# Two-layer trunk: forgetting attention plus retention, then gated three-branch attention

A Trainium2 kernel in Tile, and a series of changes to it. Each change is traced through the code, then its result is given.

`Feed` holds 608 projection steps in a list. `load` brings each weight chunk in by DMA, `split` cuts it into a high part `wh` and a low part `wl`, and each step issues three TensorE matmuls for one `k` slice into a PSUM bank, with a `done` callback on the last slice. The attention code is written between calls of `feed.run(n)`, so the counts fix where each projection stands in code order relative to the code that writes its input and reads its output. ScalarE does the exponentials and most copies, VectorE reads PSUM and does the reductions, and GpSimd takes elementwise work in SBUF. The scheduler tracks reads and writes of tiles in code order and places all semaphores; tiles of one tag share the slots of their pool.

## The inputs

The reference program's inputs, by name, type and shape:

~~~text
x: float32 [1, 256, 1024]
even_norm_g: float32 [1, 1024]
even_w_in: float32 [1, 1024, 4104]
even_b_f: float32 [1, 8]
even_gn_g: float32 [1, 512]
even_w_out: float32 [1, 1024, 1024]
odd_norm_g: float32 [1, 1024]
odd_w_in: float32 [1, 1024, 3632]
odd_b_gate: float32 [1, 48]
odd_pe_k: float32 [1, 32, 64]
odd_pe_v: float32 [1, 32, 64]
odd_wk1: float32 [1, 2048, 256]
odd_wk2: float32 [1, 256, 64]
odd_wv1: float32 [1, 2048, 256]
odd_wv2: float32 [1, 256, 64]
odd_w_out: float32 [1, 1024, 1024]
final_g: float32 [1024]
~~~

## The kernel

This version passes the check below.

~~~python
import math
from contextlib import ExitStack
import numpy as np
import concourse.bass as bass
import concourse.tile as tile
from concourse import mybir
from concourse._compat import with_exitstack
F32 = mybir.dt.float32
F32R = mybir.dt.float32r
BF = mybir.dt.bfloat16
AF = mybir.ActivationFunctionType
OP = mybir.AluOpType
PS = bass.MemoryType.PSUM
P = 128
D = 1024
S = 256
KT = D // P
BIG = 1.0e30
_C = {}
_n = 0
for _name, _w in (("U", 512), ("onehot", 8), ("mask", 384), ("ident", 128), ("bones", 128),
                  ("T0", 272), ("T1A", 272), ("T1B", 256), ("rowm", 1), ("qs", 8), ("zm", 128)):
    _C[_name] = (_n, _n + _w)
    _n += _w
NCONST = _n
NEARLY = _C["T0"][0]
WMAX = 280
WARM = 24
EARLY = 4
CMP_LATE = 1
MANUAL = 0
FR = (2, 3, 3, 8, 3)
RR = (2, 0, 9)
NR = (5, 3, 1, 3, 2, 2)
FS = (2, 1)
HID = (8, 8, 2)
N0 = (4, 0, 8, 0, 0, 10)
LEAD = 24
E = dict(whi="AAAA", wlo="VVVV", xhi="AAAAAAAA", x0hi="AVAVAVAV", w0hi="AAAV", xb="G", sq="A", acc="G", yhi="A", ylo="G", yb="G", sz="G",
         q2h="AA", q2l="GG", a0="A", a1="V", ac="V", norm="GGGG", pn="G", kh="AA", kl="VV", ab="VVVV", pT="A", cs="GG", xg="AAAAAAAA")
FIN = (("V", 0, 1), ("G", 1, 1), ("V", 2, 2), ("G", 4, 1), ("V", 5, 3))
@with_exitstack
def trunk_kernel(ctx: ExitStack, tc: tile.TileContext, a: dict):
    nc = tc.nc
    V, A, G, T = nc.vector, nc.scalar, nc.gpsimd, nc.tensor
    cp = ctx.enter_context(tc.tile_pool(name="cp", bufs=1))
    stp = ctx.enter_context(tc.tile_pool(name="stp", bufs=3))
    whp = ctx.enter_context(tc.tile_pool(name="whp", bufs=3))
    wlp = ctx.enter_context(tc.tile_pool(name="wlp", bufs=3))
    wk = ctx.enter_context(tc.tile_pool(name="wk", bufs=2))
    ps_p = ctx.enter_context(tc.tile_pool(name="ps_p", bufs=2, space=PS))
    ps_s = ctx.enter_context(tc.tile_pool(name="ps_s", bufs=3, space=PS))
    ps_t = ctx.enter_context(tc.tile_pool(name="ps_t", bufs=2, space=PS))
    ps_o = ctx.enter_context(tc.tile_pool(name="ps_o", bufs=1, space=PS))
    if MANUAL:
        ctx.enter_context(tc.manual_schedule(engines={mybir.EngineType.PE}))
    def bank(kind, name):
        pool, tag = {"p": (ps_p, "pp"), "s": (ps_s, "ps"), "t": (ps_t, "pt"), "o": (ps_o, "po")}[kind]
        return pool.tile([P, 512], F32, tag=tag, name=name)
    A.preload_act_table_set("natural_log_exp_and_others")
    xT = cp.tile([P, KT, S], F32, name="xT")
    gv = cp.tile([P, 28], F32, name="gv")
    cst = cp.tile([P, NCONST], F32, name="cst")
    bias = cp.tile([P, 56], F32, name="bias")
    def C(name, lo=0, hi=None):
        b, e = _C[name]
        return cst[:, b + lo:(e if hi is None else b + hi)]
    ident, bones = C("ident"), C("bones")
    ones = cp.tile([P, P], F32, name="ones")
    G.memset(ones, 1.0)
    eps = cp.tile([P, 2], F32, name="eps")
    V.memset(eps[:, 0:1], 1e-6)
    V.memset(eps[:, 1:2], 1e-5)
    def copy(e, o, x):
        if e == "A":
            A.activation(o, x, AF.Copy)
        elif e == "V":
            V.tensor_copy(o, x)
        else:
            G.tensor_scalar(o, x, 1.0, 1.0, op0=OP.mult, op1=OP.mult)
    def binary(e, o, x, y, op):
        (V if e == "V" else G).tensor_tensor(o, x, y, op=op)
    def scale(e, o, x, c):
        if e == "A":
            A.activation(o, x, AF.Copy, scale=c)
        else:
            (V if e == "V" else G).tensor_scalar(o, x, c, 1.0, op0=OP.mult, op1=OP.mult)
    class Split:
        def __init__(s, name, tag):
            s.h = cp.tile([P, KT, S], F32R, tag=tag + "h", name=name + "h")
            s.l = cp.tile([P, KT, S], F32R, tag=tag + "l", name=name + "l")
            s.b = cp.tile([P, KT, S], BF, tag=tag + "b", name=name + "b")
        def put_scaled(s, k, x, g, e="xhi"):
            scale(E[e][k], s.h[:, k], x, g)
            V.scalar_tensor_tensor(s.l[:, k], x, g, s.h[:, k].bitcast(F32), op0=OP.mult, op1=OP.subtract)
            copy(E["xb"], s.b[:, k], s.h[:, k].bitcast(F32))
        def put(s, k, y):
            copy(E["yhi"], s.h[:, k], y)
            binary(E["ylo"], s.l[:, k], y, s.h[:, k].bitcast(F32), OP.subtract)
            copy(E["yb"], s.b[:, k], s.h[:, k].bitcast(F32))
    class Feed:
        def __init__(s):
            s.steps, s.chunks, s.at = [], [], 0
            s.loaded = s.cut = 0
        def chunk(s, ap, n, units, order=None):
            c = dict(ap=ap, n=n, start=len(s.steps), st=None, w=None)
            s.chunks.append(c)
            fns = [u(c) for u in units]
            for i, k in (order or [(i, k) for i in range(len(units)) for k in range(KT)]):
                s.steps.append(lambda f=fns[i], k=k: f(k))
        def load(s, parts=1, between=None):
            c = s.chunks[s.loaded]
            n = c["n"]
            c["st"] = stp.tile([P, KT, WMAX], F32, tag="stage", name=f"st{s.loaded}")
            q = KT // parts
            for i in range(parts):
                nc.sync.dma_start(c["st"][:, q * i:q * i + q, :n], c["ap"][:, q * i:q * i + q, :])
                if between:
                    between(i)
            s.loaded += 1
        def split(s):
            i, q = divmod(s.cut, 4)
            c = s.chunks[i]
            n, st = c["n"], c["st"]
            if q == 0:
                c["w"] = (whp.tile([P, KT, WMAX], F32R, tag="wh", name=f"wh{i}"),
                          wlp.tile([P, KT, WMAX], BF, tag="wl", name=f"wl{i}"))
            wh, wl = c["w"]
            k = slice(2 * q, 2 * q + 2)
            copy(E["whi" if i else "w0hi"][q], wh[:, k, :n], st[:, k, :n])
            binary(E["wlo"][q], wl[:, k, :n], st[:, k, :n], wh[:, k, :n].bitcast(F32), OP.subtract)
            s.cut += 1
            if q == 3 and s.loaded < len(s.chunks):
                s.load()
        def due(s):
            i, q = divmod(s.cut, 4)
            return i < s.loaded and s.at >= s.chunks[i]["start"] - LEAD + 4 * q
        def run(s, n=1):
            for _ in range(n):
                if s.due():
                    s.split()
                s.steps[s.at]()
                s.at += 1
    feed = Feed()
    def mtile(col, x, kind, name, done):
        def make(c):
            o = []
            def step(k):
                wh, wl = c["w"]
                if k == 0:
                    o.append(bank(kind, "pp_" + name))
                p = o[0][:, :S]
                cs = slice(col * P, col * P + P)
                T.matmul(p, wh[:, k, cs], x.h[:, k], start=(k == 0), stop=False)
                T.matmul(p, wh[:, k, cs], x.l[:, k], start=False, stop=False)
                T.matmul(p, wl[:, k, cs], x.b[:, k], start=False, stop=(k == KT - 1))
                if k == KT - 1:
                    done(p)
            return step
        return make
    def vtile(tt, x, kind, name, done):
        def make(c):
            o = []
            def step(k):
                wh, wl = c["w"]
                n = c["n"]
                if k == 0:
                    o.append(bank(kind, "pp_" + name))
                p = o[0][:, :n]
                ts = slice(tt * P, tt * P + P)
                T.matmul(p, x.h[:, k, ts], wh[:, k, :n], start=(k == 0), stop=False)
                T.matmul(p, x.l[:, k, ts], wh[:, k, :n], start=False, stop=False)
                T.matmul(p, x.b[:, k, ts], wl[:, k, :n], start=False, stop=(k == KT - 1))
                if k == KT - 1:
                    done(p)
            return step
        return make
    class Norm:
        def __init__(s, name, last=None):
            s.name, s.last, s.tail = name, last, None
            s.acc = cp.tile([P, S], F32, tag="nacc", name="acc_" + name)
        def add(s, k, x):
            if k == 0:
                A.activation(s.acc, x, AF.Square)
            else:
                sq = wk.tile([P, S], F32, tag="sq", name=f"sq_{s.name}{k}")
                if E["sq"] == "A":
                    A.activation(sq, x, AF.Square)
                else:
                    binary(E["sq"], sq, x, x, OP.mult)
                if k == s.last:
                    s.tail = sq
                else:
                    binary(E["acc"], s.acc, s.acc, sq, OP.add)
        def rsqrt(s, p, o):
            A.activation(o, p, AF.Ln, scale=1.0 / D, bias=eps[:, 0:1])
            A.activation(o, o, AF.Exp, scale=-0.5)
        def row(s):
            p = bank("t", "pn_" + s.name)
            T.matmul(p[:, :S], ones, s.acc, start=True, stop=s.tail is None)
            if s.tail is not None:
                T.matmul(p[:, :S], ones, s.tail, start=False, stop=True)
            s.R = cp.tile([P, S], F32, tag="R", name="R_" + s.name)
            s.rsqrt(p[:, :S], s.R)
        def col(s):
            p = bank("t", "pc_" + s.name)
            for tt in range(2):
                T.matmul(p[:, tt:tt + 1], s.acc[:, tt * P:tt * P + P], ones[:, 0:1], start=True, stop=True)
            s.r = cp.tile([P, 2], F32, tag="rc", bufs=2, name="r_" + s.name)
            s.rsqrt(p[:, :2], s.r)
    def sigmoid_(o, x):
        A.activation(o, x, AF.Exp, scale=-1.0)
        A.activation(o, o, AF.Ln, bias=1.0)
        A.activation(o, o, AF.Exp, scale=-1.0)
    SZ = {}
    def z_done(n, key):
        def done(p):
            z = wk.tile([P, S], F32, tag="z", name=f"z{key}")
            V.tensor_tensor(z, p, n.R, op=OP.mult)
            sz = wk.tile([P, S], F32, tag="sz", bufs=3, name=f"sz{key}")
            sigmoid_(sz, z)
            binary(E["sz"], sz, sz, z, OP.mult)
            SZ[key] = sz
        return done
    x0, y0 = Split("x0", "x"), Split("y0", "y")
    n0, n1, n2 = Norm("n0"), Norm("n1"), Norm("n2", KT - 1)
    vt = cp.tile([P, 2, 1024], F32, tag="vt_ab", name="vt")
    fl = cp.tile([P, 2, 8], F32, name="fl")
    Q, K = {}, {}
    def v0_done(c, tt):
        def done(p):
            if c == 0:
                held.append(p)
                return
            if c == 1:
                if tt == 0:
                    n0.col()
                    n0.row()
                    for i in range(2):
                        scaled(0, i, held[i])
            scaled(c, tt, p)
        return done
    held = []
    def scaled(c, tt, p):
        r = n0.r[:, tt:tt + 1]
        d = vt[:, tt, c * 256:c * 256 + 256]
        A.activation(d, p[:, :256], AF.Copy, scale=r)
        if c == 0:
            V.scalar_tensor_tensor(fl[:, tt], p[:, 256:264], r, bias[:, :8], op0=OP.mult, op1=OP.add)
            if tt == 1:
                forget()
        if c == FS[0] and tt == FS[1]:
            forget_sum()
        if c >= 2:
            d3 = d.rearrange("p (h e) -> p h e", h=4)
            mu = wk.tile([P, 4], F32, tag="mu", name=f"mu{c}{tt}")
            V.tensor_reduce(out=mu, in_=d3, op=OP.add, axis=mybir.AxisListType.X)
            V.tensor_scalar(mu, mu, -1.0 / 64, None, op0=OP.mult)
            V.tensor_tensor(d3, d3, mu.unsqueeze(2).to_broadcast([P, 4, 64]), op=OP.add)
    sp = cp.tile([P, 2, 104], F32, name="sp")
    CC = cp.tile([104, S], F32R, name="CC")
    sel = cp.tile([104, 8, P], F32R, tag="sel_vs", name="sel")
    def forget():
        V.memset(sp, 0.0)
        e = cp.tile([P, 2, 8], F32, name="spe")
        A.activation(e, fl, AF.Abs)
        A.activation(e, e, AF.Exp, scale=-1.0)
        A.activation(e, e, AF.Ln, bias=1.0)
        ng = cp.tile([P, 2, 8], F32, name="spn")
        V.tensor_scalar(ng, fl, 0.0, -1.0, op0=OP.min, op1=OP.mult)
        V.tensor_tensor(sp[:, :, 0:8], ng, e, op=OP.add)
        for i in (32, 64, 96):
            V.tensor_copy(sp[:, :, i:i + 8], sp[:, :, 0:8])
        V.tensor_copy(sel, C("onehot")[:104].unsqueeze(2).to_broadcast([104, 8, P]))
    def forget_sum():
        pc = bank("t", "pcs")
        for tt in range(2):
            T.matmul(pc[:104, :S], sp[:, tt], C("U", tt * S, tt * S + S), start=(tt == 0), stop=(tt == 1))
        A.activation(CC, pc[:104, :S], AF.Copy)
        for i in (32, 96):
            V.tensor_tensor(CC[i:i + 8], pc[i:i + 8, :S], CC[i:i + 8].bitcast(F32), op=OP.subtract)
    feed.chunk(a["w0v0"], 264, [vtile(tt, x0, "p", f"v0_0{tt}", v0_done(0, tt)) for tt in range(2)],
               [(tt, k) for k in range(KT) for tt in range(2)])
    for c in range(1, 4):
        feed.chunk(a["w0c"][c - 1], 256, [vtile(tt, x0, "s" if c == 1 else "p", f"v0_{c}{tt}", v0_done(c, tt)) for tt in range(2)])
    def q0_done(t):
        def done(p):
            Q[t] = wk.tile([P, S], F32, tag="q", name=f"q0_{t}")
            if t < 4:
                V.scalar_tensor_tensor(Q[t], p, 0.125, n0.R, op0=OP.mult, op1=OP.mult)
            else:
                V.tensor_tensor(Q[t], p, n0.R, op=OP.mult)
        return done
    def k0_done(t):
        def done(p):
            K[t] = wk.tile([P, S], F32, tag="q2", name=f"k0_{t}")
            V.tensor_tensor(K[t], p, n0.R, op=OP.mult)
        return done
    mt = []
    for t in range(9):
        if t < 8:
            mt += [("q", t, q0_done(t)), ("k", t, k0_done(t))]
        if t:
            mt.append(("z", t - 1, z_done(n0, (0, t - 1))))
    for i in range(12):
        feed.chunk(a["w0c"][3 + i], 256, [mtile(c, x0, "p", f"{nm}0_{t}", d) for c, (nm, t, d) in enumerate(mt[2 * i:2 * i + 2])])
    L0_HEAD = 4 * 16 + 16
    x1 = Split("x1", "x")
    def o0_done(m):
        def done(p):
            V.tensor_tensor(xT[:, m], p, xT[:, m], op=OP.add)
            x1.put_scaled(m, xT[:, m], gv[:, 8 + m:9 + m])
            n1.add(m, xT[:, m])
        return done
    def out_chunks(w, y, done, nm, wide, early):
        units = []
        for m in range(8):
            units.append(mtile(m % 2, y, "p" if m < 2 or m >= wide else "s", f"{nm}{m}", done(m)))
        start = len(feed.steps)
        for c in range(4):
            feed.chunk(w[c], 256, units[2 * c:2 * c + 2])
        st = feed.steps[start:]
        step = lambda m, k: st[m * 8 + k]
        order = [(m, k) for m in range(wide) for k in range(early)]
        order += [(m, k) for k in range(early, 8) for m in range(wide)]
        order += [(m, k) for m in range(wide, 8) for k in range(8)]
        feed.steps[start:] = [step(m, k) for m, k in order]
        for c in range(4):
            feed.chunks[-4 + c]["start"] = start + min(i for i, (m, k) in enumerate(order) if m // 2 == c)
    out_chunks(a["w0o"], y0, o0_done, "o0_", 4, 7)
    ab = cp.tile([P, 2, 16, 4, 16], F32, tag="vt_ab", name="ab")
    pe = cp.tile([P, 2, 2, 16], F32, name="pe")
    w2k = cp.tile([P, 2, 64], F32, name="w2k")
    w2v = cp.tile([P, 2, P], F32, name="w2v")
    def c_done(kv, u):
        def done(p):
            if kv == 0 and u == 1:
                n1.row()
                n1.col()
                V.memset(ab[:, :, :, :, 15:16], 0.0)
                build(0, 0, held[2])
            build(kv, u, p)
        return done
    def c00_done(p):
        held.append(p)
    def build(kv, u, p):
        kc = wk.tile([P, S], F32, tag="kc", name=f"kc{kv}{u}")
        V.tensor_tensor(kc, p, n1.R, op=OP.mult)
        kc4 = kc.rearrange("p (b j r) -> p b j r", j=8, r=2)
        for gi in range(2):
            gr = slice(64 * gi, 64 * gi + 64)
            for par in range(2):
                for jh in range(2):
                    binary(E["ab"][2 * gi + par],
                           ab[64 * par:64 * par + 64, kv, 8 * jh:8 * jh + 8, 2 * u + gi, 0:15],
                           kc4[gr, jh:jh + 15, :, par].rearrange("p c j -> p j c"),
                           pe[gr, kv, par, 8 * jh:8 * jh + 8].unsqueeze(2).to_broadcast([64, 8, 15]), OP.add)
    KH = cp.tile([P, 4, 528], F32R, tag="kh", name="KH")
    KL = cp.tile([P, 4, 528], F32R, tag="kl", name="KL")
    def split_keys(kf, u, c0, n, alt):
        for gi in range(2):
            r, o = slice(64 * gi, 64 * gi + 64), slice(64 - 64 * gi, 128 - 64 * gi)
            cs = slice(c0, c0 + n)
            g = 2 * u + gi
            copy(E["kh"][0], KH[r, g, cs], kf[r])
            copy(E["kh"][1], KH[o, g, cs], kf[r])
            binary(E["kl"][0], KL[r, g, cs], kf[r], KH[r, g, cs].bitcast(F32), OP.subtract)
            binary(E["kl"][1], KL[o, g, cs], kf[r], KH[r, g, cs].bitcast(F32), OP.subtract)
    def ks_done(win, u):
        def done(p):
            kf = wk.tile([P, S], F32, tag="kc", name=f"kf{win}{u}")
            if win:
                V.tensor_tensor(kf[:, 0:128], p[:, 128:256], n1.R[:, 128:256], op=OP.mult)
                V.tensor_tensor(kf[:, 128:256], p[:, 0:128], n1.R[:, 0:128], op=OP.mult)
            else:
                V.tensor_tensor(kf, p, n1.R, op=OP.mult)
            split_keys(kf, u, 0 if win else 272, S, win)
        return done
    vs = cp.tile([P, 2, 512], F32, tag="sel_vs", name="vs")
    gate = cp.tile([P, 2, 48], F32, name="gate")
    def v1_done(c, tt):
        def done(p):
            r = n1.r[:, tt:tt + 1]
            A.activation(vs[:, tt, c * 256:c * 256 + 256], p[:, :256], AF.Copy, scale=r)
            gs = slice(c * 24, c * 24 + 24)
            V.scalar_tensor_tensor(gate[:, tt, gs], p[:, 256:280], r, bias[:, 8 + c * 24:32 + c * 24], op0=OP.mult, op1=OP.add)
            if tt == 1:
                sigmoid_(gate[:, :, gs], gate[:, :, gs])
                g0 = gate[:, 0, gs].rearrange("p (h b) -> p h b", b=3)[:, :, 0]
                V.tensor_scalar(g0, g0, C("rowm"), None, op0=OP.mult)
        return done
    feed.chunk(a["w1c"][0], 256, [mtile(0, x1, "s", "kc0", c00_done), mtile(1, x1, "s", "kc1", c_done(0, 1))],
               [(u, k) for u in range(2) for k in range(7)] + [(0, 7), (1, 7)])
    feed.chunk(a["w1c"][1], 256, [mtile(u, x1, "p", f"vc{u}", c_done(1, u)) for u in range(2)])
    feed.chunk(a["w1c"][2], 256, [mtile(u, x1, "s", f"ks{u}", ks_done(0, u)) for u in range(2)])
    feed.chunk(a["w1c"][3], 256, [mtile(u, x1, "p", f"kw{u}", ks_done(1, u)) for u in range(2)])
    def v1_chunk(c):
        feed.chunk(a["w1v"][c], 280, [vtile(tt, x1, "p", f"v1_{c}{tt}", v1_done(c, tt)) for tt in range(2)])
    v1_chunk(0)
    def q1_done(t):
        def done(p):
            q = wk.tile([P, S], F32, tag="q", name=f"q1_{t}")
            V.scalar_tensor_tensor(q, p, C("qs", t, t + 1), n1.R, op0=OP.mult, op1=OP.mult)
            q2 = wk.tile([P, 2, S], F32R, tag="q2", name=f"q2_{t}")
            for j in range(2):
                r, o = slice(64 * j, 64 * j + 64), slice(64 - 64 * j, 128 - 64 * j)
                copy(E["q2h"][j], q2[r, j], q[r])
                binary(E["q2l"][j], q2[o, j], q[r], q2[r, j].bitcast(F32), OP.subtract)
            Q[t] = q2
        return done
    mt = [("q", 0, q1_done(0))]
    for t in range(8):
        if t < 7:
            mt.append(("q", t + 1, q1_done(t + 1)))
        mt.append(("z", t, z_done(n1, (1, t))))
    for i in range(8):
        feed.chunk(a["w1c"][4 + i], 256, [mtile(c, x1, "p", f"{nm}1_{t}", d) for c, (nm, t, d) in enumerate(mt[2 * i:2 * i + 2])])
        if i == 0:
            q1_steps = feed.steps[-8:]
            del feed.steps[-8:]
            v1_chunk(1)
            feed.steps += q1_steps
    y1 = Split("y1", "y")
    x2 = xT
    def o1_done(m):
        def done(p):
            V.tensor_tensor(x2[:, m], p, xT[:, m], op=OP.add)
            n2.add(m, x2[:, m])
            scale(E["xg"][m], x2[:, m], x2[:, m], gv[:, 16 + m:17 + m])
        return done
    out_chunks(a["w1o"], y1, o1_done, "o1_", 5, 6)
    nc.sync.dma_start(gv, a["gv"])
    wz = cp.tile([P, S], BF, name="wz")
    V.memset(wz, 0.0)
    pw = bank("o", "warm")
    for i in range(WARM):
        T.matmul(pw[:, :S], wz[:, :P], wz, start=True, stop=True)
    nc.sync.dma_start(xT[:, 0:2], a["xT"][:, 0:2])
    def more(i):
        if i < 3:
            nc.sync.dma_start(xT[:, 2 * i + 2:2 * i + 4], a["xT"][:, 2 * i + 2:2 * i + 4])
    feed.load(4, more)
    feed.load(2)
    nc.sync.dma_start(bias[:, :8], a["bf"].to_broadcast([P, 8]))
    nc.sync.dma_start(cst[:, :NEARLY], a["cst"][:, :NEARLY])
    feed.load(2)
    for k in range(KT):
        x0.put_scaled(k, xT[:, k], gv[:, k:k + 1], "x0hi")
        if k % 2:
            feed.split()
    for i in range(EARLY):
        feed.split()
    for k in range(KT):
        n0.add(k, xT[:, k])
    feed.run(L0_HEAD)
    dec = []
    for i in range(2):
        d = cp.tile([P, 4, 384], F32, tag="kh" if i == 0 else "kl", name=f"dec{i}")
        nc.sync.dma_start(d, a["dec"][:, 4 * i:4 * i + 4])
        dec.append(d)
    HALF = (slice(0, 128), slice(128, 384))
    PT = {}
    def fox_s(t, j):
        h = 2 * t + j
        r = slice(64 * j, 64 * j + 64)
        rc = slice(64 * j, 64 * j + 40)
        q, k = Q[t], K[t]
        s = bank("s", f"s0_{h}")
        T.matmul(s[:, 0:256], sel[rc, h], CC[rc], start=True, stop=False)
        T.matmul(s[:, 0:128], q[r, 0:128], k[r, 0:128], start=False, stop=True)
        T.matmul(s[:, 256:512], sel[rc, h], CC[rc], start=True, stop=False)
        T.matmul(s[:, 256:512], q[r, 128:256], k[r, :], start=False, stop=True)
        ns = wk.tile([P, 384], F32, tag="ns", name=f"ns0_{h}")
        st = wk.tile([P, 6], F32, tag="st0", name=f"st0_{h}")
        p = wk.tile([P, 384], F32, tag="p", name=f"p0_{h}")
        for i, cs in enumerate(HALF):
            V.tensor_tensor_reduce(out=ns[:, cs], in0=s[:, (0, 256)[i]:(128, 512)[i]], in1=C("mask")[:, cs], scale=-1.0, scalar=3e38,
                                   op0=OP.add, op1=OP.min, accum_out=st[:, i:i + 1])
        for i, cs in enumerate(HALF):
            A.activation(p[:, cs], ns[:, cs], AF.Exp, scale=-1.0, bias=st[:, i:i + 1], accum_out=st[:, 2 + i:3 + i])
        V.reciprocal(st[:, 4:6], st[:, 2:4])
        for i, cs in enumerate(HALF):
            scale(E["pn"], p[:, cs], p[:, cs], st[:, 4 + i:5 + i])
        PT[t, j] = p
    def fox_t(t, j):
        p = PT[t, j]
        pt = bank("t", f"pt0_{t}{j}")
        for i in range(3):
            T.transpose(pt[:, i * P:i * P + P], p[:, i * P:i * P + P], ident)
        PT[t, j] = wk.tile([P, 384], F32, tag="a0", name=f"pT0_{t}{j}")
        copy(E["pT"], PT[t, j], pt[:, :384])
    def pv(po, t, m, h0):
        for j in range(2):
            T.matmul(po[64 * j:64 * j + 64, :S], vt[:, 0, (h0 + j) * 64:(h0 + j) * 64 + 64], m[j][:, 0:256], start=True, stop=False)
        for j in range(2):
            T.matmul(po[64 * j:64 * j + 64, 128:256], vt[:, 1, (h0 + j) * 64:(h0 + j) * 64 + 64], m[j][:, 256:384], start=False, stop=True)
    def fox_o(t):
        po = bank("o", f"po0_{t}")
        pv(po, t, [PT[t, 0], PT[t, 1]], 2 * t)
        y = wk.tile([P, S], F32, tag="y", name=f"y0_{t}")
        V.tensor_tensor(y, po[:, :S], SZ[0, t], op=OP.mult)
        y0.put(t, y)
    for t in range(4):
        feed.run(FR[0])
        fox_s(t, 0)
        feed.run(FR[1])
        if t:
            fox_o(t - 1)
        feed.run(FR[2])
        fox_s(t, 1)
        feed.run(FR[3])
        fox_t(t, 0)
        feed.run(FR[4])
        fox_t(t, 1)
        feed.run(24 - sum(FR))
    AT, PO = {}, {}
    def ret_s(t, j):
        h = 2 * t + j
        r = slice(64 * j, 64 * j + 64)
        q, k = Q[4 + t], K[4 + t]
        s = bank("s", f"sr_{h}")
        T.matmul(s[:, 0:256], k[r, 0:128], q[r, :], start=True, stop=True)
        T.matmul(s[:, 256:384], k[r, 128:256], q[r, 128:256], start=True, stop=True)
        AT[j] = wk.tile([P, 384], F32, tag="a0", name=f"at_{h}")
        V.tensor_tensor(AT[j], s[:, :384], dec[h // 4][:, h % 4], op=OP.mult)
    def ret_o(t):
        po = PO[t] = bank("o", f"por_{t}")
        pv(po, t, [AT[0], AT[1]], 8 + 2 * t)
        sq = wk.tile([P, S], F32, tag="kc", name=f"gsq_{t}")
        A.activation(sq, po[:, :S], AF.Square)
        return sq
    def ret_n(t, sq):
        pv_ = bank("t", f"pv_{t}")
        T.matmul(pv_[:, :S], bones, sq, start=True, stop=True)
        A.activation(sq, pv_[:, :S], AF.Ln, bias=eps[:, 1:2])
        A.activation(sq, sq, AF.Exp, scale=-0.5)
        sz = SZ[0, 4 + t]
        binary(E["sz"], sz, sz, sq, OP.mult)
        y = wk.tile([P, S], F32, tag="y", name=f"yr_{t}")
        V.scalar_tensor_tensor(y, PO[t][:, :S], gv[:, 24 + t:25 + t], sz, op0=OP.mult, op1=OP.mult)
        y0.put(4 + t, y)
    sq = None
    for t in range(4):
        feed.run(RR[0])
        if t:
            ret_n(t - 1, sq)
        else:
            fox_o(3)
        feed.run(RR[1])
        ret_s(t, 0)
        ret_s(t, 1)
        feed.run(RR[2])
        sq = ret_o(t)
        feed.run(24 - sum(RR) if t < 3 else 18 - sum(RR))
    ret_n(3, sq)
    nc.sync.dma_start(cst[:, NEARLY:], a["cst"][:, NEARLY:])
    nc.sync.dma_start(bias[:, 8:], a["bg"].to_broadcast([P, 48]))
    nc.sync.dma_start(pe, a["pe"])
    nc.sync.dma_start(w2k, a["w2k"])
    nc.sync.dma_start(w2v, a["w2v"])
    feed.run(64 - 10)
    w1 = {}
    def load_w1(i):
        w1[i] = wk.tile([P, 2, 2, 256], F32, tag="w1", name=f"w1_{i}")
        nc.sync.dma_start(w1[i], a["wkv1"][:, :, 2 * i:2 * i + 2].rearrange("v p j n -> p v j n"))
    load_w1(0)
    load_w1(1)
    feed.run(16 * 3)
    ph = bank("o", "ph")
    for qr in range(8):
        for j in range(2):
            for kv in range(2):
                T.matmul(ph[64 * kv:64 * kv + 64, :256], ab[:, kv, 2 * qr + j].rearrange("p g c -> p (g c)"),
                         w1[qr][:, kv, j], start=(qr == 0 and j == 0), stop=(qr == 7 and j == 1))
        if qr < 6:
            load_w1(qr + 2)
        feed.run(2)
    hid = wk.tile([P, 256], F32, tag="y", name="hid")
    hs = wk.tile([P, 256], F32, tag="kc", name="hs")
    A.activation(hid, ph[:, :256], AF.Copy)
    sigmoid_(hs, hid)
    V.tensor_tensor(hid, hid, hs, op=OP.mult)
    feed.run(HID[0])
    pt = bank("t", "pth")
    for hh in range(2):
        T.transpose(pt[:, hh * P:hh * P + P], hid[:, hh * P:hh * P + P], ident)
    hidT = wk.tile([P, 2, P], F32, tag="y", name="hidT")
    A.activation(hidT, pt[:, :256], AF.Copy)
    feed.run(HID[1])
    pk = bank("t", "pkc")
    hidTk = hidT[:, :, 0:64].rearrange("p h (u g c) -> p h u g c", u=2, g=2)
    for hh in range(2):
        for gi in range(2):
            T.matmul(pk[64 * gi:64 * gi + 64, 0:32], w2k[:, hh], hidTk[:, hh, :, gi], start=(hh == 0), stop=(hh == 1))
    kcf = cp.tile([P, 2, 16], F32, name="kcf")
    V.tensor_copy(kcf, pk[:, 0:32].rearrange("p (u c) -> p u c", u=2))
    for u in range(2):
        split_keys(kcf[:, u], u, 256, 16, 0)
    zch = cp.tile([64, 2, P], F32R, name="zch")
    zcl = cp.tile([64, 2, P], F32R, name="zcl")
    for u in range(2):
        pz = bank("t", f"pz{u}")
        for hh in range(2):
            T.matmul(pz[:32, :P], hidT[:, hh, 64 + 32 * u:96 + 32 * u], w2v[:, hh], start=(hh == 0), stop=(hh == 1))
        zc = wk.tile([32, P], F32, tag="kc", name=f"zc{u}")
        V.tensor_tensor(zc, pz[:32, :P], C("zm")[:32], op=OP.mult)
        for r in range(0, 64, 32):
            V.tensor_copy(zch[r:r + 32, u], zc)
            V.tensor_tensor(zcl[r:r + 32, u], zc, zch[0:32, u].bitcast(F32), op=OP.subtract)
    feed.run(24 - sum(HID) + HID[2])
    SM, PC, PX, AX, AC = {}, {}, {}, {}, {}
    def nsa_s(t, j):
        u = t // 4
        g = 2 * u + j
        h = (t % 4) + 8 * u + 4 * j
        slope = 2.0 ** (-0.5 * (h + 1))
        q = Q[t]
        sA, sB, sC = (bank("s", f"s{i}_{t}{j}") for i in range(3))
        for o, qs, cs in ((sA, slice(0, 128), slice(128, 400)), (sB, slice(128, 256), slice(0, 272)),
                          (sC, slice(128, 256), slice(272, 528))):
            n = cs.stop - cs.start
            T.matmul(o[:, :n], q[:, j, qs], KH[:, g, cs], start=True, stop=False)
            T.matmul(o[:, :n], q[:, j, qs], KL[:, g, cs], start=False, stop=True)
        if j == 0:
            PC[t] = (wk.tile([P, 2, 2, 16], F32, tag="nsc", name=f"nsc_{t}"),
                     wk.tile([P, 2, 2], F32, tag="mxc", name=f"mxc_{t}"))
        nsc, mxc = PC[t]
        ns = wk.tile([P, 768], F32, tag="ns", name=f"ns_{t}{j}")
        p = wk.tile([P, 768], F32, tag="p", name=f"p_{t}{j}")
        st = wk.tile([P, 2, 2, 3], F32, tag="st1", name=f"st_{t}{j}")
        def soft(pp, tab, lo, n, out, acc):
            V.tensor_tensor_reduce(out=out, in0=pp[:, lo:lo + n], in1=C(tab, lo, lo + n), scale=-slope, scalar=3e38,
                                   op0=OP.add, op1=OP.min, accum_out=acc)
        main = ((sA, "T0", 272 - 128, 128, 0, 0, 0), (sA, "T0", 0, 128, 128, 0, 1),
                (sB, "T1A", 0, 256, 256, 1, 1), (sC, "T1B", 0, 256, 512, 1, 0))
        soft(sA, "T0", 128, 16, nsc[:, j, 0], mxc[:, j, 0:1])
        for i, (pp, tab, lo, n, d, qt, br) in enumerate(main):
            soft(pp, tab, lo, n, ns[:, d:d + n], st[:, qt, br, 0:1])
            if i == 2:
                soft(sB, "T1A", 256, 16, nsc[:, j, 1], mxc[:, j, 1:2])
        for pp, tab, lo, n, d, qt, br in main:
            A.activation(p[:, d:d + n], ns[:, d:d + n], AF.Exp, scale=-1.0, bias=st[:, qt, br, 0:1], accum_out=st[:, qt, br, 1:2])
        V.reciprocal(st[:, :, :, 2], st[:, :, :, 1])
        V.tensor_tensor(st[:, :, :, 2], st[:, :, :, 2], gate[:, :, 6 * t + 3 * j + 1:6 * t + 3 * j + 3], op=OP.mult)
        for i, (pp, tab, lo, n, d, qt, br) in enumerate(main):
            scale(E["norm"][i], p[:, d:d + n], p[:, d:d + n], st[:, qt, br, 2:3])
        PX[t, j] = p
        if j == 1 and not CMP_LATE:
            nsa_cmp(t)
    def nsa_cmp(t):
            nsc, mxc = PC[t]
            pc = wk.tile([P, 2, 2, 16], F32, tag="pc", name=f"pc_{t}")
            binary(E["cs"][0], nsc, nsc, mxc.unsqueeze(3).to_broadcast([P, 2, 2, 16]), OP.subtract)
            for jj in range(2):
                A.activation(pc[:, :, jj], nsc[:, jj], AF.Exp, scale=-1.0)
            sc = wk.tile([P, 2, 2], F32, tag="sc", name=f"sc_{t}")
            V.tensor_reduce(out=sc, in_=pc, op=OP.add, axis=mybir.AxisListType.X)
            V.reciprocal(sc, sc)
            V.tensor_tensor(sc, sc, gate[:, :, 6 * t:6 * t + 6:3], op=OP.mult)
            binary(E["cs"][1], pc, pc, sc.unsqueeze(3).to_broadcast([P, 2, 2, 16]), OP.mult)
            PC[t] = pc
    def nsa_t(t, j):
        p = PX[t, j]
        ptA = bank("t", f"ptA_{t}{j}")
        for i, c0 in enumerate((0, 512, 128, 384)):
            T.transpose(ptA[:, i * P:i * P + P], p[:, c0:c0 + P], ident)
        a0 = wk.tile([P, 512], F32, tag="a0", name=f"a0_{t}{j}")
        copy(E["a0"], a0, ptA)
        ptB = bank("t", f"ptB_{t}{j}")
        for i, c0 in enumerate((640, 256)):
            T.transpose(ptB[:, i * P:i * P + P], p[:, c0:c0 + P], ident)
        a1 = wk.tile([P, 256], F32, tag="a1", name=f"a1_{t}{j}")
        copy(E["a1"], a1, ptB[:, :256])
        AX[t, j] = a0, a1
    def nsa_c(t):
        ptC = bank("t", f"ptC_{t}")
        for qt in range(2):
            T.transpose(ptC[:32, qt * P:qt * P + P], PC[t][:, qt].rearrange("p j c -> p (j c)"), ident)
        AC[t] = wk.tile([64, 256], F32R, tag="ac", name=f"ac_{t}")
        copy(E["ac"], AC[t][0:32], ptC[:32, :256])
        V.tensor_tensor(AC[t][32:64], ptC[:32, :256], AC[t][0:32].bitcast(F32), op=OP.subtract)
    def nsa_o(t):
        u = t // 4
        po = bank("o", f"po1_{t}")
        T.matmul(po[:, :S], zch[:, u], AC[t], start=True, stop=False)
        T.matmul(po[:, :S], zcl[:, u], AC[t], start=False, stop=False)
        for br in range(2):
            for kt in range(2):
                for j in range(2):
                    vc = br * 256 + (2 * u + j) * 64
                    m = AX[t, j][kt]
                    n = 256 - 128 * kt
                    T.matmul(po[64 * j:64 * j + 64, 256 - n:256], vs[:, kt, vc:vc + 64], m[:, br * n:br * n + n],
                             start=False, stop=(br == 1 and kt == 1))
        y = wk.tile([P, S], F32, tag="y", name=f"y1_{t}")
        V.tensor_tensor(y, po[:, :S], SZ[1, t], op=OP.mult)
        y1.put(t, y)
    for t in range(8):
        n = list(N0 if t == 0 else NR)
        if t == 7:
            n = [3, 3, 3, 3, 0, 6]
        feed.run(n[0])
        nsa_s(t, 0)
        feed.run(n[1])
        if t:
            if CMP_LATE:
                nsa_cmp(t - 1)
            nsa_t(t - 1, 1)
        feed.run(n[2])
        nsa_s(t, 1)
        feed.run(n[3])
        if t:
            nsa_c(t - 1)
        feed.run(n[4])
        if t:
            nsa_o(t - 1)
        feed.run(n[5])
        nsa_t(t, 0)
        feed.run((16 if t else 32) - sum(n) if t < 7 else 6)
    if CMP_LATE:
        nsa_cmp(7)
    nsa_t(7, 1)
    feed.run(3)
    nsa_c(7)
    feed.run(3)
    nsa_o(7)
    feed.run(len(feed.steps) - feed.at)
    n2.row()
    for i, (e, m, n) in enumerate(FIN):
        o = x2[:, m:m + n]
        binary(e, o, o, n2.R[:, None, :].to_broadcast([P, n, S]), OP.mult)
        (nc.sync if i % 2 == 0 else nc.scalar).dma_start(
            a["out"][m * P:(m + n) * P].rearrange("(m p) s -> p m s", p=P), o)
def _constants():
    f = np.float32
    p = np.arange(P)
    c = np.zeros((P, NCONST), f)
    def put(name, v):
        b, e = _C[name]
        c[:v.shape[0], b:e] = v
    put("ident", np.eye(P))
    oh = np.zeros((104, 8))
    for h in range(8):
        oh[h::32, h] = 1.0
    put("onehot", oh)
    put("bones", np.kron(np.eye(2), np.full((64, 64), 1.0 / 64)))
    diag = np.where(p[None, :] <= p[:, None], 0.0, -BIG)
    put("mask", np.concatenate([diag, np.zeros((P, P)), diag], 1))
    tok = np.arange(S)
    put("U", np.concatenate([(p + tt * P)[:, None] <= tok[None, :] for tt in range(2)], 1))
    big = -BIG * 100
    def dist(t, pos):
        d = pos[None, :] - t[:, None]
        return np.where(d <= 0, d, big)
    cend = np.where(np.arange(16) < 15, 16 * np.arange(16) + 31, 100000)
    put("T0", np.concatenate([dist(p, p), dist(p, cend), dist(p, p)], 1))
    put("T1A", np.concatenate([dist(p + P, p + P), dist(p + P, p), dist(p + P, cend)], 1))
    put("T1B", dist(p + P, tok))
    put("rowm", (p >= 31)[:, None])
    qs = np.zeros((P, 8))
    for t in range(8):
        for j in range(2):
            h = (t % 4) + 8 * (t // 4) + 4 * j
            qs[64 * j:64 * j + 64, t] = 0.125 / 2.0 ** (-0.5 * (h + 1))
    put("qs", qs)
    put("zm", np.kron(np.eye(2), np.ones((16, 64))))
    lg = np.log(1.0 - 2.0 ** (-5.0 - np.arange(8)))
    d = p[None, :] - p[:, None]
    dia = np.where(d >= 0, np.exp(lg[:, None, None] * np.maximum(d, 0)), 0.0)
    off = np.exp(lg[:, None, None] * (d + P))
    dec = (np.concatenate([dia, off, dia], 2) * 0.125).transpose(1, 0, 2).astype(f)
    return c, np.ascontiguousarray(dec)
def _layout(i):
    asc = np.ascontiguousarray
    def rows(w):
        return w.reshape(w.shape[0] // P, P, w.shape[1]).transpose(1, 0, 2)
    def chunks(w):
        return asc(np.stack([rows(w[:, c:c + 256]) for c in range(0, w.shape[1], 256)]))
    def per(v):
        return v.reshape(-1, P).T
    i = {k: np.asarray(v) for k, v in i.items()}
    cat = np.concatenate
    w0 = i["even_w_in"][0]
    qf, kf, vf, fl, qr, kr, vr, z = np.split(w0, np.cumsum([512, 512, 512, 8, 512, 512, 512]), axis=1)
    r = {}
    r["xT"] = asc(i["x"][0].T.reshape(KT, P, S).transpose(1, 0, 2))
    r["gv"] = asc(cat([per(i["even_norm_g"][0]), per(i["odd_norm_g"][0]), per(i["final_g"]), per(i["even_gn_g"][0])], 1))
    r["bf"] = asc(i["even_b_f"].reshape(1, 8))
    r["w0v0"] = asc(rows(cat([vf[:, :256], fl], 1)))
    col = lambda w, t: w[:, P * t:P * t + P]
    cols = [vf[:, 256:], vr]
    for t in range(9):
        if t < 8:
            q, k = (qf, kf) if t < 4 else (qr, kr)
            cols += [col(q, t % 4), col(k, t % 4)]
        if t:
            cols.append(col(z, t - 1))
    r["w0c"] = chunks(cat(cols, 1))
    r["w0o"] = chunks(i["even_w_out"][0])
    w1 = i["odd_w_in"][0]
    q, kc, vc, ks, vs, kw, vw, gl, z = np.split(w1, np.cumsum([1024, 256, 256, 256, 256, 256, 256, 48]), axis=1)
    heads = [(t % 4) + 8 * (t // 4) + 4 * j for t in range(8) for j in range(2)]
    hp = lambda w: w.reshape(w.shape[0], 16, -1)[:, heads].reshape(w.shape)
    q, z, gl = hp(q), hp(z), hp(gl)
    r["bg"] = asc(hp(i["odd_b_gate"].reshape(1, 48)))
    r["w1v"] = asc(np.stack([rows(cat([vs, gl[:, :24]], 1)), rows(cat([vw, gl[:, 24:]], 1))]))
    cols = [kc, vc, ks, kw]
    cols.append(col(q, 0))
    for t in range(8):
        if t < 7:
            cols.append(col(q, t + 1))
        cols.append(col(z, t))
    r["w1c"] = chunks(cat(cols, 1))
    r["w1o"] = chunks(i["odd_w_out"][0].reshape(16, 64, D)[heads].reshape(D, D))
    r["wkv1"] = asc(np.stack([rows(i["odd_wk1"][0]), rows(i["odd_wv1"][0])]))
    r["w2k"] = asc(rows(i["odd_wk2"][0]))
    v2 = i["odd_wv2"][0]
    r["w2v"] = asc(rows(cat([v2, v2], 1)))
    pe = np.stack([i["odd_pe_k"][0], i["odd_pe_v"][0]])
    pe = pe.reshape(2, 16, 2, 64).transpose(3, 0, 2, 1)
    r["pe"] = asc(cat([pe, pe], 0))
    r["cst"], r["dec"] = _constants()
    return r
def kernel(**inputs):
    import concourse.bacc as _bacc
    from concourse.bass_utils import run_bass_kernel_spmd as _run
    arrays = {f"in_{k}_dram": v for k, v in _layout(inputs).items()}
    nc = _bacc.Bacc("TRN2", target_bir_lowering=False, num_devices=1)
    aps = {}
    for name, v in arrays.items():
        aps[name[3:-5]] = nc.dram_tensor(name, v.shape, mybir.dt.from_np(v.dtype), kind="ExternalInput").ap()
    aps["out"] = nc.dram_tensor("out_0_dram", (D, S), F32, kind="ExternalOutput").ap()
    with tile.TileContext(nc) as tc:
        trunk_kernel(tc, aps)
    r = _run(nc, [arrays], core_ids=[0])
    return np.ascontiguousarray(r.results[0]["out_0_dram"].T)[None]
~~~

## The check

Each version is built for the chip and then run in the instruction-level simulator with its race detector on. The run must end, and the outputs must be finite and agree with the reference within bounds. A version can fail by a data race (a PSUM bank conflict among them), a semaphore race, a deadlock, NaN or inf, wrong values, a read of memory that it has not written, or a refusal by the build. The simulator fills memory that was never written with NaN and refuses most reads of bytes that still belong to an earlier tile. Tile gives a tile its slot at its first write; tiles of one tag take their slots in the order in which the code first writes them, while other ready work may be reordered; a deadlock over slots is found when the kernel is built.

## Change 1, to the kernel above

~~~diff
--- before.py
+++ after.py
@@ -445,7 +445,7 @@
     nc.sync.dma_start(cst[:, :NEARLY], a["cst"][:, :NEARLY])
     feed.load(2)
     for k in range(KT):
-        x0.put_scaled(k, xT[:, k], gv[:, k:k + 1], "x0hi")
+        x0.put_scaled(k, xT[:, k], gv[:, k:k + 1])
         if k % 2:
             feed.split()
     for i in range(EARLY):
@@ -607,7 +607,7 @@
         for r in range(0, 64, 32):
             V.tensor_copy(zch[r:r + 32, u], zc)
             V.tensor_tensor(zcl[r:r + 32, u], zc, zch[0:32, u].bitcast(F32), op=OP.subtract)
-    feed.run(24 - sum(HID) + HID[2])
+    feed.run(40 - sum(HID) + HID[2])
     SM, PC, PX, AX, AC = {}, {}, {}, {}, {}
     def nsa_s(t, j):
         u = t // 4
~~~

The change puts every `x0.h` slice of the first layer on ScalarE by dropping `"x0hi"`, and runs 16 more feed steps before the `nsa_s` loop. Two things are to be checked: whether each slice of `y1` is written by `nsa_o` before a `w1o` feed step reads it, and whether the two slots of tag `"q2"` suffice with the `q1_done` steps moved earlier.

The `w1o` steps begin at number 544 of the feed, and `out_chunks(a["w1o"], y1, o1_done, "o1_", 5, 6)` reads slices 0 to 5 for `m` 0 in steps 544 to 549. `feed.at` is 400 after the `HID[1]` steps; the changed line adds 24, iteration 0 adds 32 and iterations 1 to 5 add 80, so iteration 6 starts at 536. Its first five counts, 5, 3, 1, 3 and 2, bring it to 550. Step 549 multiplies `x.h[:, k]` with `k` 5, and only then does the code call `nsa_o(5)`, the one writer of that slice. `y1.h` took the single `"yh"` slot at slice 0, so the bytes read still hold `y0.h`.

For `"q2"`, `q1_done(3)` runs in iteration 1 at step 463 and needs the slot of `Q[1]`, which `nsa_s(1, 1)` has yet to read. Those matmuls need nothing from `Q[3]`, so they go first.

Steps 579 to 581 also read slice 7 ahead of `nsa_o(7)`, but slice 5 comes first: memory that `y1` has not written.

Verdict: it reads memory that it has not written, or goes out of bounds.

Result: the version read memory that it had not written, or went out of bounds.

~~~text
RuntimeError: Attempt to read data for sbuf tensor y1h_117 (id: 37) accessed memory that's potentially conflicting with
  - y0h_95 (line 90, id: 15)
~~~

## Change 2, to the kernel above

~~~diff
--- before.py
+++ after.py
@@ -29,15 +29,15 @@
 EARLY = 4
 CMP_LATE = 1
 MANUAL = 0
-FR = (2, 3, 3, 8, 3)
+FR = (4, 3, 11, 3)
 RR = (2, 0, 9)
-NR = (5, 3, 1, 3, 2, 2)
+NR = (5, 2, 1, 4, 2, 2)
 FS = (2, 1)
-HID = (8, 8, 2)
-N0 = (4, 0, 8, 0, 0, 10)
-LEAD = 24
-E = dict(whi="AAAA", wlo="VVVV", xhi="AAAAAAAA", x0hi="AVAVAVAV", w0hi="AAAV", xb="G", sq="A", acc="G", yhi="A", ylo="G", yb="G", sz="G",
-         q2h="AA", q2l="GG", a0="A", a1="V", ac="V", norm="GGGG", pn="G", kh="AA", kl="VV", ab="VVVV", pT="A", cs="GG", xg="AAAAAAAA")
+HID = (7, 8, 1)
+N0 = (5, 0, 8, 0, 0, 9)
+LEAD = 22
+E = dict(whi="AAAA", wlo="VVVV", xhi="AAAAAAAA", x0hi="AAAVAAAV", w0hi="AAAV", xb="G", sq="A", acc="G", yhi="A", ylo="G", yb="G", sz="G",
+         q2h="AA", q2l="GG", a0="A", a1="V", ac="V", norm="GGGG", pn="G", kh="AA", kl="VV", ab="VVVV", pT="A", cs="GG", tree="VGG", xg="AAAAAAAA")
 FIN = (("V", 0, 1), ("G", 1, 1), ("V", 2, 2), ("G", 4, 1), ("V", 5, 3))
 @with_exitstack
 def trunk_kernel(ctx: ExitStack, tc: tile.TileContext, a: dict):
@@ -142,7 +142,7 @@
                 s.steps[s.at]()
                 s.at += 1
     feed = Feed()
-    def mtile(col, x, kind, name, done):
+    def mtile(col, xs, kind, name, done):
         def make(c):
             o = []
             def step(k):
@@ -151,6 +151,7 @@
                     o.append(bank(kind, "pp_" + name))
                 p = o[0][:, :S]
                 cs = slice(col * P, col * P + P)
+                x = xs() if callable(xs) else xs
                 T.matmul(p, wh[:, k, cs], x.h[:, k], start=(k == 0), stop=False)
                 T.matmul(p, wh[:, k, cs], x.l[:, k], start=False, stop=False)
                 T.matmul(p, wl[:, k, cs], x.b[:, k], start=False, stop=(k == KT - 1))
@@ -222,7 +223,8 @@
             binary(E["sz"], sz, sz, z, OP.mult)
             SZ[key] = sz
         return done
-    x0, y0 = Split("x0", "x"), Split("y0", "y")
+    x0 = Split("x0", "x")
+    sq0 = cp.tile([P, KT, S], F32, tag="yl", name="sq0")
     n0, n1, n2 = Norm("n0"), Norm("n1"), Norm("n2", KT - 1)
     vt = cp.tile([P, 2, 1024], F32, tag="vt_ab", name="vt")
     fl = cp.tile([P, 2, 8], F32, name="fl")
@@ -327,7 +329,7 @@
         feed.steps[start:] = [step(m, k) for m, k in order]
         for c in range(4):
             feed.chunks[-4 + c]["start"] = start + min(i for i, (m, k) in enumerate(order) if m // 2 == c)
-    out_chunks(a["w0o"], y0, o0_done, "o0_", 4, 7)
+    out_chunks(a["w0o"], lambda: y0, o0_done, "o0_", 4, 7)
     ab = cp.tile([P, 2, 16, 4, 16], F32, tag="vt_ab", name="ab")
     pe = cp.tile([P, 2, 2, 16], F32, name="pe")
     w2k = cp.tile([P, 2, 64], F32, name="w2k")
@@ -428,7 +430,7 @@
             n2.add(m, x2[:, m])
             scale(E["xg"][m], x2[:, m], x2[:, m], gv[:, 16 + m:17 + m])
         return done
-    out_chunks(a["w1o"], y1, o1_done, "o1_", 5, 6)
+    out_chunks(a["w1o"], lambda: y1, o1_done, "o1_", 5, 6)
     nc.sync.dma_start(gv, a["gv"])
     wz = cp.tile([P, S], BF, name="wz")
     V.memset(wz, 0.0)
@@ -450,8 +452,11 @@
             feed.split()
     for i in range(EARLY):
         feed.split()
-    for k in range(KT):
-        n0.add(k, xT[:, k])
+    for i in range(4):
+        A.activation(sq0[:, 2 * i:2 * i + 2], xT[:, 2 * i:2 * i + 2], AF.Square)
+    for i, e in zip((4, 2, 1), E["tree"]):
+        binary(e, sq0[:, :i] if i > 1 else n0.acc, sq0[:, :i] if i > 1 else sq0[:, 0],
+               sq0[:, i:2 * i] if i > 1 else sq0[:, 1], OP.add)
     feed.run(L0_HEAD)
     dec = []
     for i in range(2):
@@ -460,16 +465,24 @@
         dec.append(d)
     HALF = (slice(0, 128), slice(128, 384))
     PT = {}
-    def fox_s(t, j):
+    SF = {}
+    def fox_s(t):
+        q, k = Q[t], K[t]
+        s = [bank("s", f"s0_{2 * t + j}") for j in range(2)]
+        r = [slice(64 * j, 64 * j + 64) for j in range(2)]
+        rc = [slice(64 * j, 64 * j + 40) for j in range(2)]
+        for cs in (slice(0, 256), slice(256, 512)):
+            for j in range(2):
+                T.matmul(s[j][:, cs], sel[rc[j], 2 * t + j], CC[rc[j]], start=True, stop=False)
+            for j in range(2):
+                if cs.start:
+                    T.matmul(s[j][:, cs], q[r[j], 128:256], k[r[j], :], start=False, stop=True)
+                else:
+                    T.matmul(s[j][:, 0:128], q[r[j], 0:128], k[r[j], 0:128], start=False, stop=True)
+        SF[t] = s
+    def fox_e(t, j):
         h = 2 * t + j
-        r = slice(64 * j, 64 * j + 64)
-        rc = slice(64 * j, 64 * j + 40)
-        q, k = Q[t], K[t]
-        s = bank("s", f"s0_{h}")
-        T.matmul(s[:, 0:256], sel[rc, h], CC[rc], start=True, stop=False)
-        T.matmul(s[:, 0:128], q[r, 0:128], k[r, 0:128], start=False, stop=True)
-        T.matmul(s[:, 256:512], sel[rc, h], CC[rc], start=True, stop=False)
-        T.matmul(s[:, 256:512], q[r, 128:256], k[r, :], start=False, stop=True)
+        s = SF[t][j]
         ns = wk.tile([P, 384], F32, tag="ns", name=f"ns0_{h}")
         st = wk.tile([P, 6], F32, tag="st0", name=f"st0_{h}")
         p = wk.tile([P, 384], F32, tag="p", name=f"p0_{h}")
@@ -494,6 +507,7 @@
             T.matmul(po[64 * j:64 * j + 64, :S], vt[:, 0, (h0 + j) * 64:(h0 + j) * 64 + 64], m[j][:, 0:256], start=True, stop=False)
         for j in range(2):
             T.matmul(po[64 * j:64 * j + 64, 128:256], vt[:, 1, (h0 + j) * 64:(h0 + j) * 64 + 64], m[j][:, 256:384], start=False, stop=True)
+    y0 = Split("y0", "y")
     def fox_o(t):
         po = bank("o", f"po0_{t}")
         pv(po, t, [PT[t, 0], PT[t, 1]], 2 * t)
@@ -502,15 +516,15 @@
         y0.put(t, y)
     for t in range(4):
         feed.run(FR[0])
-        fox_s(t, 0)
+        fox_s(t)
+        fox_e(t, 0)
+        fox_e(t, 1)
         feed.run(FR[1])
         if t:
             fox_o(t - 1)
         feed.run(FR[2])
-        fox_s(t, 1)
+        fox_t(t, 0)
         feed.run(FR[3])
-        fox_t(t, 0)
-        feed.run(FR[4])
         fox_t(t, 1)
         feed.run(24 - sum(FR))
     AT, PO = {}, {}
~~~

The change pairs both heads in `fox_s`, replaces the `n0.add` loop with a tree over `sq0`, creates `y0` later through a lambda, and retunes step counts. Two things are to be checked: whether the slot of tag `"yl"` passes from `sq0` to `y0.l` to `y1.l` only after each tile's last reader, and whether each `start=True` in `fox_s` leaves its bank's other columns intact.

The last reader of `sq0` is the third `binary` of the tree, which adds `sq0[:, 0]` and `sq0[:, 1]` into `n0.acc`, ahead of `feed.run(L0_HEAD)`. `y0.l` is first written by `y0.put(t, y)` in `fox_o(0)`, in iteration 1 of the fox loop, and last read by the `w0o` steps 256 to 319, where `lambda: y0` resolves as each step runs. `y1.l` is first written by `nsa_o(0)`, with `feed.at` at 454. Each takes 8 KiB per partition. A slot is given at the first write, so the order is `sq0`, `y0.l`, `y1.l`, and no reader of one waits on the next.

In `fox_s` each head has its own bank. The `start=True` on columns 0:256 and the `start=False` on 0:128 precede the `start=True` on 256:512. The Trainium skill, in "PSUM — Partial Sum Buffer", says such a start clears the written-bits of the whole bank but not its data. Nothing accumulates into 0:256 afterwards, so `fox_e` reads complete sums. The new counts keep producers first: `fox_s(t)` stands at 84, 108, 132 and 156, after `k0_done(t)` at steps 79, 95, 119 and 143, and `nsa_o(5)`, `nsa_o(6)` and `nsa_o(7)` stand at 534, 548 and 566, before the `w1o` steps that first read their slices, 549, 574 and 579.

Verdict: it passes the check.

Result: the version passed the check.

## Change 3, to the kernel above

~~~diff
--- before.py
+++ after.py
@@ -36,8 +36,8 @@
 HID = (8, 8, 2)
 N0 = (4, 0, 8, 0, 0, 10)
 LEAD = 24
-E = dict(whi="AAAA", wlo="VVVV", xhi="AAAAAAAA", x0hi="AVAVAVAV", w0hi="AAAV", xb="G", sq="A", acc="G", yhi="A", ylo="G", yb="G", sz="G",
-         q2h="AA", q2l="GG", a0="A", a1="V", ac="V", norm="GGGG", pn="G", kh="AA", kl="VV", ab="VVVV", pT="A", cs="GG", xg="AAAAAAAA")
+E = dict(whi="AAAA", wlo="VVVV", xhi="AAAAAAAA", x0hi="AVAVAVAV", w0hi="AAAV", xlo="V", xb="G", sq="A", acc="G", yhi="A", ylo="G", yb="G", sz="G",
+         q2h="AA", q2l="GG", a0="A", a1="V", ac="V", norm="GGGG", pn="G", kh="AA", kl="VV", ab="VVVV", pT="A", cs="VV", xg="AAAAAAAA")
 FIN = (("V", 0, 1), ("G", 1, 1), ("V", 2, 2), ("G", 4, 1), ("V", 5, 3))
 @with_exitstack
 def trunk_kernel(ctx: ExitStack, tc: tile.TileContext, a: dict):
@@ -92,7 +92,8 @@
             s.b = cp.tile([P, KT, S], BF, tag=tag + "b", name=name + "b")
         def put_scaled(s, k, x, g, e="xhi"):
             scale(E[e][k], s.h[:, k], x, g)
-            V.scalar_tensor_tensor(s.l[:, k], x, g, s.h[:, k].bitcast(F32), op0=OP.mult, op1=OP.subtract)
+            (V if E["xlo"] == "V" else G).scalar_tensor_tensor(
+                s.l[:, k], x, g, s.h[:, k].bitcast(F32), op0=OP.mult, op1=OP.subtract)
             copy(E["xb"], s.b[:, k], s.h[:, k].bitcast(F32))
         def put(s, k, y):
             copy(E["yhi"], s.h[:, k], y)
~~~

The change moves the two `binary(E["cs"][...])` operations of `nsa_cmp` from GpSimd to VectorE and makes the engine of the `s.l` write in `put_scaled` selectable, set to VectorE. Two things are to be checked: whether the in-place `nsc` and `pc` updates stay ordered against ScalarE's `Exp` writes, and whether the VectorE work added by `nsa_cmp` leaves every slot wait satisfiable.

`soft` on VectorE fills `nsc` and `mxc` of one `t` in `nsa_s(t, 0)` and `nsa_s(t, 1)`, and `nsa_cmp` for that `t` is called only after both. Inside it the subtract rewrites `nsc`, two ScalarE `Exp` calls read `nsc[:, jj]` and write `pc[:, :, jj]`, and VectorE then reduces `pc` into `sc` and multiplies `pc` in place. Each of these instructions reads what an earlier one wrote, and the scheduler tracks every such read and places the waits that it needs. The `Exp` reads follow the subtract, and the multiply follows both `Exp` writes.

Tags `"nsc"`, `"mxc"`, `"pc"` and `"sc"` have two slots each in `wk`. The `nsc` of `t` plus 2 needs the slot that `nsa_cmp` for `t` frees one iteration earlier. A `pc` needs the slot of two `t` before, last read by the transposes of an `nsa_c` coded earlier. Each wait points back in the code, so moving 16 operations to VectorE closes no circle. `E["xlo"]` is `"V"`, so `put_scaled` issues the same instruction.

Verdict: it passes the check.

Result: the version passed the check.

## Change 4, on top of change 2

~~~diff
--- before.py
+++ after.py
@@ -33,6 +33,9 @@
 RR = (2, 0, 9)
 NR = (5, 2, 1, 4, 2, 2)
 FS = (2, 1)
+HW = (40, 3, 3, 3, 3, 3, 3, 3, 3)
+N8 = (5, 4, 4)
+N7 = (4, 3, 2, 3, 0, 6)
 HID = (7, 8, 1)
 N0 = (5, 0, 8, 0, 0, 9)
 LEAD = 22
@@ -528,15 +531,18 @@
         fox_t(t, 1)
         feed.run(24 - sum(FR))
     AT, PO = {}, {}
-    def ret_s(t, j):
-        h = 2 * t + j
-        r = slice(64 * j, 64 * j + 64)
+    def ret_s(t):
         q, k = Q[4 + t], K[4 + t]
-        s = bank("s", f"sr_{h}")
-        T.matmul(s[:, 0:256], k[r, 0:128], q[r, :], start=True, stop=True)
-        T.matmul(s[:, 256:384], k[r, 128:256], q[r, 128:256], start=True, stop=True)
-        AT[j] = wk.tile([P, 384], F32, tag="a0", name=f"at_{h}")
-        V.tensor_tensor(AT[j], s[:, :384], dec[h // 4][:, h % 4], op=OP.mult)
+        s = [bank("s", f"sr_{2 * t + j}") for j in range(2)]
+        r = [slice(64 * j, 64 * j + 64) for j in range(2)]
+        for j in range(2):
+            T.matmul(s[j][:, 0:256], k[r[j], 0:128], q[r[j], :], start=True, stop=True)
+        for j in range(2):
+            T.matmul(s[j][:, 256:384], k[r[j], 128:256], q[r[j], 128:256], start=True, stop=True)
+        for j in range(2):
+            h = 2 * t + j
+            AT[j] = wk.tile([P, 384], F32, tag="a0", name=f"at_{h}")
+            V.tensor_tensor(AT[j], s[j][:, :384], dec[h // 4][:, h % 4], op=OP.mult)
     def ret_o(t):
         po = PO[t] = bank("o", f"por_{t}")
         pv(po, t, [AT[0], AT[1]], 8 + 2 * t)
@@ -561,8 +567,7 @@
         else:
             fox_o(3)
         feed.run(RR[1])
-        ret_s(t, 0)
-        ret_s(t, 1)
+        ret_s(t)
         feed.run(RR[2])
         sq = ret_o(t)
         feed.run(24 - sum(RR) if t < 3 else 18 - sum(RR))
@@ -579,7 +584,7 @@
         nc.sync.dma_start(w1[i], a["wkv1"][:, :, 2 * i:2 * i + 2].rearrange("v p j n -> p v j n"))
     load_w1(0)
     load_w1(1)
-    feed.run(16 * 3)
+    feed.run(HW[0])
     ph = bank("o", "ph")
     for qr in range(8):
         for j in range(2):
@@ -588,7 +593,7 @@
                          w1[qr][:, kv, j], start=(qr == 0 and j == 0), stop=(qr == 7 and j == 1))
         if qr < 6:
             load_w1(qr + 2)
-        feed.run(2)
+        feed.run(HW[1 + qr])
     hid = wk.tile([P, 256], F32, tag="y", name="hid")
     hs = wk.tile([P, 256], F32, tag="kc", name="hs")
     A.activation(hid, ph[:, :256], AF.Copy)
@@ -712,7 +717,7 @@
     for t in range(8):
         n = list(N0 if t == 0 else NR)
         if t == 7:
-            n = [3, 3, 3, 3, 0, 6]
+            n = list(N7)
         feed.run(n[0])
         nsa_s(t, 0)
         feed.run(n[1])
@@ -730,13 +735,13 @@
             nsa_o(t - 1)
         feed.run(n[5])
         nsa_t(t, 0)
-        feed.run((16 if t else 32) - sum(n) if t < 7 else 6)
+        feed.run((16 if t else 32) - sum(n) if t < 7 else N8[0])
     if CMP_LATE:
         nsa_cmp(7)
     nsa_t(7, 1)
-    feed.run(3)
+    feed.run(N8[1])
     nsa_c(7)
-    feed.run(3)
+    feed.run(N8[2])
     nsa_o(7)
     feed.run(len(feed.steps) - feed.at)
     n2.row()
~~~

The change merges `ret_s` into a two-head call and sets the feed steps around the `ph` matmuls and the last `nsa` iterations from `HW`, `N7` and `N8`. Two things are to be checked: whether `build` has written all of `ab` before the `ph` matmuls that follow `HW[0]`, and whether `nsa_o` writes each `y1` slice before a `w1o` step reads it.

`feed.at` is 320 when `load_w1(0)` is coded, and `HW[0]` brings it to 360. Step 335 runs `c_done(0, 1)`, which clears column 15 of `ab` and builds `kv` 0 for both `u`, the first from `held[2]`. `vc0` ends with step 343 and `vc1` with step 351, and these build `kv` 1. Four builds of eight `binary` writes cover columns 0:15 for both halves of the partitions, all 16 rows and all four groups. All stand before step 360, so the `ph` matmuls wait for a complete `ab`.

The eight counts of 3 bring `feed.at` to 384, the `HID` lines to 408, iteration 0 to 440 and six iterations of 16 to 536. The `w1o` order reads slices 0 to 5 from step 544, slice 6 from 574 and slice 7 from 579. `nsa_o(5)` stands at 534, `nsa_o(6)` at 536+4+3+2+3, which is 548, and `nsa_o(7)` at 554+5+4+4, which is 567. Each slice is written ahead of its first reader.

Verdict: it passes the check.

Result: the version passed the check.

## Change 5, to the kernel above

~~~diff
--- before.py
+++ after.py
@@ -384,9 +384,9 @@
             A.activation(vs[:, tt, c * 256:c * 256 + 256], p[:, :256], AF.Copy, scale=r)
             gs = slice(c * 24, c * 24 + 24)
             V.scalar_tensor_tensor(gate[:, tt, gs], p[:, 256:280], r, bias[:, 8 + c * 24:32 + c * 24], op0=OP.mult, op1=OP.add)
-            if tt == 1:
-                sigmoid_(gate[:, :, gs], gate[:, :, gs])
-                g0 = gate[:, 0, gs].rearrange("p (h b) -> p h b", b=3)[:, :, 0]
+            if c == 1 and tt == 1:
+                sigmoid_(gate, gate)
+                g0 = gate[:, 0].rearrange("p (h b) -> p h b", b=3)[:, :, 0]
                 V.tensor_scalar(g0, g0, C("rowm"), None, op0=OP.mult)
         return done
     feed.chunk(a["w1c"][0], 256, [mtile(0, x1, "s", "kc0", c00_done), mtile(1, x1, "s", "kc1", c_done(0, 1))],
~~~

The change replaces the two per-half `sigmoid_` and `rowm` passes over `gate` with a single pass over the whole tile, after the last tile of `v1_done`. Two things are to be checked: whether the `gate` columns that `nsa_s` reads already hold sigmoid values at each read, and whether the `g0` view of `gate[:, 0]` covers exactly the columns that `rowm` must scale.

`v1_chunk(0)` fills `gate` columns 0:24 in steps 384 to 399 with `p * r` plus the bias. `v1_chunk(1)` occupies steps 408 to 423, and under the new condition `c == 1 and tt == 1` the only `sigmoid_(gate, gate)` is coded at step 423. `feed.at` is 408 at the start of the `nsa_s` loop. `N0` is `(4, 0, 8, 0, 0, 10)`, so `nsa_s(0, 0)` is coded at 412 and `nsa_s(0, 1)` at 420. Both multiply `st[:, :, :, 2]` by `gate[:, :, 6 * t + 3 * j + 1:6 * t + 3 * j + 3]`, columns 1:3 and 4:6, which still hold raw logits. The scheduler keeps the code order of reads and writes of the same bytes, so the sigmoid waits for these reads; there is no race, only an early read.

The `g0` view takes every third column of all 48 in `gate[:, 0]`, the same 16 columns as the two halves together, and `nsa_cmp(0)` first reads them at 448. That place holds.

The first head pair's two direct branches are weighted by logits, so slice 0 of `y1`, and through `w1o` the output, has wrong values.

Verdict: it gives wrong values.

Result: the version gave wrong values.

~~~text
output 0 (1, 256, 1024): relative error 8.279e-01 (under 2e-2 is asked for); farthest at (0, 128, 977): -1.7955355644226074 for 2.840775966644287
~~~

## Change 6, on top of change 4

~~~diff
--- before.py
+++ after.py
@@ -33,9 +33,6 @@
 RR = (2, 0, 9)
 NR = (5, 2, 1, 4, 2, 2)
 FS = (2, 1)
-HW = (40, 3, 3, 3, 3, 3, 3, 3, 3)
-N8 = (5, 4, 4)
-N7 = (4, 3, 2, 3, 0, 6)
 HID = (7, 8, 1)
 N0 = (5, 0, 8, 0, 0, 9)
 LEAD = 22
@@ -433,7 +430,7 @@
             n2.add(m, x2[:, m])
             scale(E["xg"][m], x2[:, m], x2[:, m], gv[:, 16 + m:17 + m])
         return done
-    out_chunks(a["w1o"], lambda: y1, o1_done, "o1_", 5, 6)
+    out_chunks(a["w1o"], y1, o1_done, "o1_", 5, 6)
     nc.sync.dma_start(gv, a["gv"])
     wz = cp.tile([P, S], BF, name="wz")
     V.memset(wz, 0.0)
@@ -455,11 +452,8 @@
             feed.split()
     for i in range(EARLY):
         feed.split()
-    for i in range(4):
-        A.activation(sq0[:, 2 * i:2 * i + 2], xT[:, 2 * i:2 * i + 2], AF.Square)
-    for i, e in zip((4, 2, 1), E["tree"]):
-        binary(e, sq0[:, :i] if i > 1 else n0.acc, sq0[:, :i] if i > 1 else sq0[:, 0],
-               sq0[:, i:2 * i] if i > 1 else sq0[:, 1], OP.add)
+    for k in range(KT):
+        n0.add(k, xT[:, k])
     feed.run(L0_HEAD)
     dec = []
     for i in range(2):
@@ -584,7 +578,7 @@
         nc.sync.dma_start(w1[i], a["wkv1"][:, :, 2 * i:2 * i + 2].rearrange("v p j n -> p v j n"))
     load_w1(0)
     load_w1(1)
-    feed.run(HW[0])
+    feed.run(16 * 3)
     ph = bank("o", "ph")
     for qr in range(8):
         for j in range(2):
@@ -593,7 +587,7 @@
                          w1[qr][:, kv, j], start=(qr == 0 and j == 0), stop=(qr == 7 and j == 1))
         if qr < 6:
             load_w1(qr + 2)
-        feed.run(HW[1 + qr])
+        feed.run(2)
     hid = wk.tile([P, 256], F32, tag="y", name="hid")
     hs = wk.tile([P, 256], F32, tag="kc", name="hs")
     A.activation(hid, ph[:, :256], AF.Copy)
@@ -717,7 +711,7 @@
     for t in range(8):
         n = list(N0 if t == 0 else NR)
         if t == 7:
-            n = list(N7)
+            n = [3, 3, 3, 3, 0, 6]
         feed.run(n[0])
         nsa_s(t, 0)
         feed.run(n[1])
@@ -735,13 +729,13 @@
             nsa_o(t - 1)
         feed.run(n[5])
         nsa_t(t, 0)
-        feed.run((16 if t else 32) - sum(n) if t < 7 else N8[0])
+        feed.run((16 if t else 32) - sum(n) if t < 7 else 6)
     if CMP_LATE:
         nsa_cmp(7)
     nsa_t(7, 1)
-    feed.run(N8[1])
+    feed.run(3)
     nsa_c(7)
-    feed.run(N8[2])
+    feed.run(3)
     nsa_o(7)
     feed.run(len(feed.steps) - feed.at)
     n2.row()
~~~

The change restores the `n0.add` loop in place of the `sq0` tree, passes `y1` directly to `out_chunks`, and replaces `HW`, `N8` and `N7` with literal counts. Two things are to be checked: whether `sq0`, still declared under tag `"yl"`, leaves that slot usable by `y0.l` and `y1.l`, and whether `nsa_o` writes each `y1` slice before a `w1o` step reads it.

`sq0` is still created by `cp.tile([P, KT, S], F32, tag="yl", name="sq0")`, but no printed line now writes or reads it. A tile takes its slot at its first write, so `sq0` never holds the one `"yl"` slot. Its shape is the 8 KiB per partition of `y0.l`, so the slot size is unchanged. `y0.l` takes it in `fox_o(0)`, its last readers are the `w0o` steps up to 319, and `y1.l` takes it in `nsa_o(0)` at 454. `y1` exists when `out_chunks` is called, and as a `Split` it is not callable, so `mtile` uses it directly.

The restored counts bring `feed.at` from 320 to 368, 384, 408 and 440, and to 536 at iteration 7. `nsa_o(5)` stands at 534, `nsa_o(6)` at 548 and `nsa_o(7)` at 554+6+3+3, which is 566. The first reads are slices 0 to 5 from 544, slice 6 at 574 and slice 7 at 579. Every slice is written first. `n0.acc` is complete before `feed.run(L0_HEAD)`, ahead of `n0.col()`.

Verdict: it passes the check.

Result: the version passed the check.
